# A change to a kernel

A Trainium2 kernel in Tile for eight cores. Each change is traced through the code before it is run; then its result is given, and at the end why.

## The inputs

From the reference program:

~~~python
D_MODEL = 1024
BATCH = 1
SEQ = 256
DEPTH = 1
DIFF_HEADS = D_MODEL // 256
DIFF_QK_DIM = 64
DIFF_V_DIM = 2 * DIFF_QK_DIM
DIFF_WIDTH = DIFF_HEADS * DIFF_V_DIM
MOBA_HEADS = D_MODEL // 128
MOBA_HEAD_DIM = 64
MOBA_WIDTH = MOBA_HEADS * MOBA_HEAD_DIM
MOBA_BLOCK = 256
MOBA_TOPK = 3
MIX_WIDTH = DIFF_WIDTH + MOBA_WIDTH
Q_BLOCK = 128
DIFF_QK_COLS = DIFF_HEADS * 2 * DIFF_QK_DIM
IN_COLS = 2 * DIFF_QK_COLS + DIFF_WIDTH + 3 * MOBA_WIDTH
REL_BUCKETS = 32
REL_MAX_DIST = 128
N_BIAS_COLS = 2 * DIFF_HEADS + MOBA_HEADS
PEER_HEADS = 8
PEER_NKEYS = 128
PEER_N_EXPERTS = PEER_NKEYS * PEER_NKEYS
PEER_KEY_DIM = 128
PEER_TOPK = 16
PEER_CHUNK = 128
NORM_EPS = 1e-6
NEG_INF = -1e30
kernel_name = 'hymba_diffattn_moba_peer_block'
_drawn_inputs = setup_float32
def setup_float32(seed: int = 0) -> dict:
    key = jax.random.key(0)
    ks = jax.random.split(key, 18)
    D = D_MODEL
    f32 = jnp.float32
    nrm = lambda k, shape, s: jax.random.normal(k, shape, f32) * s
    return {
        'x': nrm(ks[0], (BATCH, SEQ, D), 1.0),
        'c': nrm(ks[1], (BATCH, D), 1.0),
        'rel_bias': nrm(ks[2], (REL_BUCKETS, N_BIAS_COLS), 0.5),
        'w_ada': nrm(ks[3], (DEPTH, D, 6 * D), D ** -0.5),
        'b_ada': nrm(ks[4], (DEPTH, 6 * D), 0.02),
        'norm1_g': 1.0 + nrm(ks[5], (DEPTH, D), 0.05),
        'w_in': nrm(ks[6], (DEPTH, D, IN_COLS), D ** -0.5),
        'diff_lambda': nrm(ks[7], (DEPTH, 4, DIFF_QK_DIM), 0.1),
        'diff_subln_g': 1.0 + nrm(ks[8], (DEPTH, DIFF_V_DIM), 0.05),
        'w_out': nrm(ks[9], (DEPTH, MIX_WIDTH, D), MIX_WIDTH ** -0.5),
        'norm2_g': 1.0 + nrm(ks[10], (DEPTH, D), 0.05),
        'peer_wq': nrm(ks[11], (DEPTH, D, PEER_HEADS * 2 * PEER_KEY_DIM), D ** -0.5),
        'peer_keys': nrm(ks[12], (DEPTH, PEER_HEADS, 2, PEER_NKEYS, PEER_KEY_DIM), PEER_KEY_DIM ** -0.5),
        'peer_u': nrm(ks[13], (DEPTH, PEER_N_EXPERTS, D), D ** -0.5),
        'peer_v': nrm(ks[14], (DEPTH, PEER_N_EXPERTS, D), PEER_HEADS ** -0.5),
        'final_g': 1.0 + nrm(ks[15], (D,), 0.05),
    }
def setup_float32(seed=0):
    import zlib
    import numpy as np
    out = dict(_drawn_inputs(seed))
    spreads = {}
    factors = {}
    for name, (base, spread) in spreads.items():
        noise = np.random.default_rng([zlib.crc32(name.encode()), seed]).standard_normal(out[name].shape)
        drawn = base * np.exp(spread * noise) if base else spread * noise
        out[name] = __import__('jax').numpy.asarray(drawn.astype(out[name].dtype))
    for name, factor in factors.items():
        out[name] = (out[name] * factor).astype(out[name].dtype)
    return out
def setup_inputs():
    return {k: jnp.asarray(v).astype(jnp.bfloat16) for k, v in setup_float32(0).items()}
~~~

## The kernel

This version passes the check below. Parts that the changes do not touch are left out, as marked.

~~~python
import math
import ml_dtypes
import numpy as np
import concourse.bass as bass
from concourse import mybir
BF = mybir.dt.bfloat16
F32 = mybir.dt.float32
I32 = mybir.dt.int32
U32 = mybir.dt.uint32
U16 = mybir.dt.uint16
ALU = mybir.AluOpType
ACT = mybir.ActivationFunctionType
AX = mybir.AxisListType
EPS = 1e-6
CORES = ("core_a", "core_b", "hbm")
def input_shard_spec():
    return {
        "c": (None, CORES),
        "w_ada": (None, CORES, None),
        "w_out": (None, None, CORES),
        "peer_wq": (None, None, CORES),
        "peer_keys": (None, CORES, None, None, None),
        "peer_u": (None, CORES, None),
        "peer_v": (None, CORES, None),
        "final_g": (CORES,),
    }
def _bucket(n):
    n = np.asarray(n)
    nf = np.maximum(n, 1).astype(np.float32)
    large = 16 + (np.log(nf / np.float32(16)) / np.float32(math.log(8.0)) * np.float32(16)).astype(np.int32)
    return np.where(n < 16, n, np.minimum(large, 31))
# ... lines 32 to 53 left out
def kernel(tc, ins, outs):
    nc = tc.nc
    v, a, g, pe, sp = nc.vector, nc.scalar, nc.gpsimd, nc.tensor, nc.sync
# ... lines 57 to 61 left out
    def after(x, y):
        tc.add_manual_dep(
            x.ins, y.ins.name,
            mybir.DependencyInfo(mybir.DependencyClass.Sync, mybir.DependencyReason.DATA),
            reason="issue order of loads",
        )
    from contextlib import ExitStack
    with ExitStack() as st:
        P = st.enter_context(tc.sbuf_pool(name="sb", bufs=1))
        UP = st.enter_context(tc.sbuf_pool(name="up", bufs=4))
        PS = st.enter_context(tc.psum_pool(name="ps", bufs=1))
        DR = st.enter_context(tc.tile_pool(name="dr", bufs=1, space=bass.MemoryType.DRAM))
        shares = {"xt": "sA", "O10": "sA", "xn": "sB", "O20": "sB", "wqT": "sC", "O11": "sC",
                  "xT": "sD", "O21": "sD", "wada": "sE", "Ag": "sE", "hT": "sF", "WA0": "sF", "win": "sG", "WA1": "sG",
                  "dg": "sH", "ot0": "sH", "junk2": "sI", "ot1": "sI", "rb": "sJ", "rs2": "sJ",
                  "wq": "sK", "h2n": "sK", "wS1": "sK", "wk": "sM", "wS0": "sM",
                  "oc": "sN", "g2b": "sN", "pr": "sO", "yS0": "sO", "wo": "sP", "yS1": "sP", "spk0": "spk", "spk1": "spk", "sp20": "sp2", "sp21": "sp2"}
        def T(shape, dt, name):
            return P.tile(shape, dt, name=name, tag=shares.get(name, name))
        def mm_ps(shape=(128, 512), dt=F32):
            return PS.tile(list(shape), dt, tag="mm", bufs=4, name="mm")
        def tr_ps(shape=(128, 1024), dt=BF):
            return PS.tile(list(shape), dt, tag="tr", bufs=2, name="tr")
        E = mybir.EngineType
        st.enter_context(tc.manual_schedule(engines={E.PE, E.DVE, E.Activation, E.Pool, E.SP}))
        mp1 = T([128, 16], F32, "mp1"); mr1 = T([128, 8, 16], F32, "mr1")
        mp2 = T([128, 32], F32, "mp2"); mr2 = T([128, 8, 32], F32, "mr2")
        atT = T([128, 256], BF, "atT"); atA = T([128, 8, 256], BF, "atA")
        x1b = T([128, 256], BF, "x1b"); x1A = T([128, 8, 256], BF, "x1A")
        ssS = T([1, 256], F32, "ssS"); ssA = T([8, 256], F32, "ssA")
        eS = [T([48, 8, 16], BF, f"eS{t}") for t in range(2)]
        eR = [T([128, 3, 16], BF, f"eR{t}") for t in range(2)]
        wS = [None, None]
        wR = [T([128, 8, 16, 16], BF, f"wR{t}") for t in range(2)]
        yS = [None, None]
        yR = [T([128, 8, 128], BF, f"yR{t}") for t in range(2)]
        fS = [T([128, 66], I32, f"fS{t}") for t in range(2)]
        fR = [T([128, 8, 66], I32, f"fR{t}") for t in range(2)]
        shared = [mr1, mr2, atA, x1A, ssA, *eR, *wR, *yR, *fR]
        cc = st.enter_context(tc.collective(
            replica_groups=[list(range(8))], shared_outs=[s[:] for s in shared], sems=len(shared)))
        sem_of = {id(s): cc.sems[i] for i, s in enumerate(shared)}
        def xchg(dst, src, dst_ap=None, src_ap=None, **pat):
            s = sem_of[id(dst)]
            d = dst[:] if dst_ap is None else dst_ap
            inc = cc.remote_dma_broadcast_einops(d, src[:] if src_ap is None else src_ap, remote_sem=s, **pat)
            cc.wait_inc(s, inc, acquire=[dst[:]])
        AG = dict(repeat="R p f -> S p R f")
        blob = T([128, 640], BF, "blob")
# ... lines 111 to 113 left out
        xt = T([128, 2, 1024], BF, "xt")
        wada = T([128, 6144], BF, "wada")
        a.dma_start(out=ccol[:], in_=ins["c"].rearrange("o p -> p o"))
        a.dma_start(out=relx[0:32, :], in_=ins["rel_bias"][:, :])
        a.preload_act_table_set("natural_log_exp_and_others")
        for t in range(2):
            sp.dma_start(out=xt[:, t, :], in_=ins["x"][0, t * 128:(t + 1) * 128, :])
        sp.dma_start(out=blob[:], in_=blob_d[:, :])
        sp.dma_start(out=wada[:, 0:2048], in_=ins["w_ada"][0, :, 0:2048])
# ... lines 123 to 126 left out
        pid = sp.partition_id()
        sel = T([16, 2], BF, "sel")
        sp.dma_start(out=sel[:], in_=sel_d[bass.ds(pid, 1), :, :].rearrange("o a b -> (o a) b"))
# ... lines 130 to 132 left out
        L = {}
        def load_win(j):
            L["win", j] = sp.dma_start(out=win[:, j, :, :], in_=wview[:, :, bass.ds(cb + j * 512, 128)])
        load_win(0)
        flg = T([128, 18], F32, "flg")
        sp.dma_start(out=flg[:], in_=flags_d[bass.ds(pid, 1), :].broadcast_to([128, 18]))
        lamt = T([128, 4, 64], BF, "lamt")
        g.dma_start(out=lamt[:], in_=ins["diff_lambda"].rearrange("o a b -> o (a b)").broadcast_to([128, 256]).rearrange("p (a b) -> p a b", a=4))
        subc = T([128, 1], BF, "subc")
        g.dma_start(out=subc[:], in_=ins["diff_subln_g"].rearrange("o p -> p o"))
        idn = blob[:, 0:128]
# ... lines 144 to 152 left out
        qz = T([128, 2, 256], BF, "qz"); v.memset(qz[:], 0.0)
        warm = T([128, 512], BF, "warm"); v.memset(warm[:], 0.0)
        lnh = T([128, 1], F32, "lnh"); v.memset(lnh[:], math.log(0.5))
        def keep_clock(n):
            for _ in range(n):
                pe.matmul(PS.tile([128, 512], F32, tag="y", bufs=2, name="y")[:], warm[:, 0:128], warm[:], start=True, stop=True)
# ... lines 159 to 168 left out
        v.scalar_tensor_tensor(junk2[:], xt[:, 1, :], 1.0, xt[:, 1, :], ALU.mult, ALU.mult, accum_out=ss1[:, 1:2])
        def rstd(t, n, dst, ssum):
            a.activation(dst, ssum, ACT.Ln, bias=epsc[0:dst.shape[0], :], scale=1.0 / n)
            a.activation(dst, dst, ACT.Exp, bias=0.0, scale=-0.5)
        xn = T([128, 2, 1024], BF, "xn")
        pxt = []
        def norm_x(t):
            rstd(t, 1024, rs1[:, t:t + 1], ss1[:, t:t + 1])
            v.tensor_scalar(xn[:, t, :], xt[:, t, :], rs1[:, t:t + 1], None, ALU.mult)
        def transpose_x(t):
            pt = tr_ps()
            for k in range(8):
                pe.transpose(pt[:, k * 128:(k + 1) * 128], xn[:, t, k * 128:(k + 1) * 128], idn)
            pxt.append(pt)
        rc = T([128, 64], F32, "rc")
        m1 = T([16, 384], BF, "m1"); m2 = T([2, 384], BF, "m2")
        xT = T([128, 8, 256], BF, "xT")
        norm_x(0)
        pb = mm_ps()
        pe.matmul(pb[0:16, 0:384], relx[:], oneh, start=True, stop=True)
        a.copy(m1[:], pb[0:16, 0:384])
        norm_x(1)
        keep_clock(1)
        transpose_x(0)
        pm = mm_ps()
        for j in range(16):
            pe.matmul(pm[:, j:j + 1], wada[:, j * 128:(j + 1) * 128], cs[:], start=True, stop=True)
        a.copy(xT[:, :, 0:128], pxt[0][:].rearrange("p (k c) -> p k c", k=8))
        send1 = v.tensor_copy(mp1[:], pm[:, 0:16])
        xchg(mr1, mp1, **AG)
        transpose_x(1)
        pw2 = mm_ps()
        pe.matmul(pw2[0:2, 0:384], sel[:], m1[:], start=True, stop=True)
        a.copy(m2[:], pw2[0:2, 0:384])
        prow = mm_ps((128, 1024), BF)
        pe.transpose(prow[:, 0:64], rows[:], idn[0:64, 0:64])
        v.tensor_copy(xT[:, :, 128:256], pxt[1][:].rearrange("p (k c) -> p k c", k=8))
        v.tensor_copy(rc[:], prow[:, 0:64])
        scr = DR.tile([2 * 384], BF, name="scr")
        bt = T([128, 2, 256], BF, "bt")
        load_win(1)
        after(L["win", 1], send1)
        sp.dma_start(out=scr[:].rearrange("(m i) -> m i", m=2), in_=m2[:])
        load_win(2)
        win_ap = scr[0:767].unsqueeze(0)
        sp.dma_start(out=bt[:], in_=bass.AP(tensor=win_ap.tensor, offset=win_ap.offset, ap=[[1, 128], [384, 2], [1, 256]]))
        for q in range(2):
            c0 = 2048 + q * 2048
            sp.dma_start(out=wada[:, c0:c0 + 2048], in_=ins["w_ada"][0, :, c0:c0 + 2048])
        wq = T([128, 8, 256], BF, "wq")
        L["wq"] = sp.dma_start(out=wq[:], in_=ins["peer_wq"][0].rearrange("(k p) c -> p k c", p=128))
        keys = T([128, 2, 128], BF, "keys")
        sp.dma_start(out=keys[:], in_=ins["peer_keys"][0, 0].rearrange("s n d -> n s d"))
        wo = T([128, 8, 128], BF, "wo")
        sp.dma_start(out=wo[:], in_=ins["w_out"][0].rearrange("(k p) c -> p k c", p=128))
        xs = T([128, 2, 128], BF, "xs")
        sp.dma_start(out=xs[:], in_=ins["x"][0].rearrange("(t p) c -> p t c", p=128)[:, :, bass.ds(pid * 128, 128)])
        uview = ins["peer_u"][0].rearrange("(k p) c -> p k c", p=128)
        Uc = []
        def load_u(j):
            u = UP.tile([128, 2, 1024], BF, name="uc")
            L["u", j] = sp.dma_start(out=u[:], in_=uview[:, 2 * j:2 * j + 2, :])
            Uc.append(u)
        load_u(0)
        fgb = T([128, 128], BF, "fgb")
        g.dma_start(out=fgb[:], in_=ins["final_g"][:].unsqueeze(0).broadcast_to([128, 128]))
        mod1 = T([128, 16], F32, "mod1")
        v.tensor_reduce(mod1[:], mr1[:].rearrange("p r j -> p j r"), AX.X, ALU.add)
        v.tensor_tensor(mod1[:], mod1[:], rc[:, 0:16], ALU.add)
        gs1 = T([128, 8], F32, "gs1")
        v.scalar_tensor_tensor(gs1[:], mod1[:, 8:16], 1.0, rc[:, 48:56], ALU.add, ALU.mult)
        hT = T([128, 8, 256], BF, "hT")
        kT = T([128, 256], BF, "kT"); vt = T([128, 2, 128], BF, "vt")
        for k in range(8):
            if k in (2, 5, 7):
                a.activation(hT[:, k, :], xT[:, k, :], ACT.Identity, bias=mod1[:, k:k + 1], scale=gs1[:, k:k + 1])
            else:
                v.tensor_scalar(hT[:, k, :], xT[:, k, :], gs1[:, k:k + 1], mod1[:, k:k + 1], ALU.mult, ALU.add)
        keep_clock(2)
        pqk = [mm_ps(), mm_ps()]
        for j in range(2):
            for k in range(8):
                pe.matmul(pqk[j][:, 0:256], win[:, j, k, :], hT[:, k, :], start=(k == 0), stop=(k == 7))
        a.mul(qz[64:128, 1, :], pqk[0][64:128, 0:256], 0.125)
        a.mul(qz[0:64, 0, :], pqk[0][0:64, 0:256], 0.125)
        lprod = T([128, 2, 64], F32, "lprod"); lsum = T([128, 2], F32, "lsum")
        lv = lamt[:].rearrange("p (u w) d -> p u w d", u=2)
        v.tensor_tensor(lprod[:], lv[:, :, 0, :], lv[:, :, 1, :], ALU.mult)
        v.tensor_reduce(lsum[:], lprod[:], AX.X, ALU.add)
        a.activation(lsum[:], lsum[:], ACT.Exp)
        v.tensor_copy(kT[:], pqk[1][:, 0:256])
        pv = mm_ps()
        def v_proj(t):
            for k in range(8):
                pe.matmul(pv[:, t * 128:(t + 1) * 128], hT[:, k, t * 128:(t + 1) * 128], win[:, 2, k, :],
                          start=(k == 0), stop=(k == 7))
        v_proj(0)
        nm = T([128, 2, 2], F32, "nm"); Z = T([128, 2, 2], F32, "Z")
        pr = T([128, 2, 2, 256], BF, "pr")
        def logits(qt, m, dst):
            W = 256 if qt else 128
            pe.matmul(dst, flip, bt[:, m, 256 - W:256], start=True, stop=False)
            pe.matmul(dst, qz[:, m, qt * 128:(qt + 1) * 128], kT[:, 0:W], start=False, stop=True)
        def exps(qt, m, src):
            a.activation(pr[:, qt, m, 0:src.shape[-1]], src, ACT.Exp, bias=nm[:, qt, m:m + 1], scale=1.0,
                         accum_out=Z[:, qt, m:m + 1])
        for m in range(2):
            lg = mm_ps()
            logits(1, m, lg[:, 0:256])
            v.tensor_reduce(nm[:, 1, m:m + 1], lg[:, 0:256], AX.X, ALU.max, negate=True)
            exps(1, m, lg[:, 0:256])
        lg = mm_ps()
        lv0 = lg[:, 0:256].rearrange("p (m k) -> p m k", m=2)
        for m in range(2):
            logits(0, m, lv0[:, m, :])
        v.tensor_reduce(nm[:, 0, :], lv0, AX.X, ALU.max, negate=True)
        for m in range(2):
            exps(0, m, lv0[:, m, :])
        v_proj(1)
        v.tensor_copy(vt[:], pv[:, 0:256].rearrange("p (t c) -> p t c", t=2))
        nlam = T([128, 1], F32, "nlam")
        v.scalar_tensor_tensor(nlam[:], lsum[:, 1:2], -0.2, lsum[:, 0:1], ALU.add, ALU.subtract)
        alp = T([128, 2, 2], F32, "alp")
        av = alp[:].rearrange("p n m -> p (n m)")
        v.scalar_tensor_tensor(av, flg[:, 4:8], nlam[:], flg[:, 0:4], ALU.mult, ALU.add)
        gcol = T([128, 1], F32, "gcol")
        v.tensor_scalar(gcol[:], subc[:], 0.8, None, ALU.mult)
        v.tensor_scalar(gcol[:], gcol[:], flg[:, 8:9], flg[:, 9:10], ALU.mult, ALU.add)
        nf = T([128, 1], F32, "nf")
        v.tensor_scalar(nf[:], flg[:, 8:9], -0.5, None, ALU.mult)
        kyT = T([128, 2, 128], BF, "kyT"); wqT = T([128, 2, 1024], BF, "wqT"); wk = T([128, 8, 256], BF, "wk")
        def wq_transpose(s, eng):
            pw = tr_ps()
            for k in range(8):
                pe.transpose(pw[:, k * 128:(k + 1) * 128], wq[:, k, s * 128:(s + 1) * 128], idn)
            (a.copy if eng is a else v.tensor_copy)(wqT[:, s, :], pw[:])
        def key_transpose():
            pky = mm_ps((128, 1024), BF)
            for s in range(2):
                pe.transpose(pky[:, s * 128:(s + 1) * 128], keys[:, s, :], idn)
            a.copy(kyT[:], pky[:, 0:256].rearrange("p (s n) -> p s n", s=2))
        def wk_fold(kk, eng):
            pw = PS.tile([128, 512], F32, tag="y", bufs=2, name="y")
            for k in range(2 * kk, 2 * kk + 2):
                for s in range(2):
                    o = (k - 2 * kk) * 256 + s * 128
                    pe.matmul(pw[:, o:o + 128], wqT[:, s, k * 128:(k + 1) * 128], kyT[:, s, :], start=True, stop=True)
            (a.copy if eng is a else v.tensor_copy)(wk[:, 2 * kk:2 * kk + 2, :].rearrange("p k c -> p (k c)"), pw[:])
        UT = T([128, 16, 8, 128], BF, "UT")
        def u_transpose(e, eng, early=False):
            pu = PS.tile([128, 1024], BF, tag="y", bufs=2, name="yt") if early else tr_ps()
            for k in range(8):
                pe.transpose(pu[:, k * 128:(k + 1) * 128], Uc[e // 2][:, e % 2, k * 128:(k + 1) * 128], idn)
            (a.copy if eng is a else v.tensor_copy)(UT[:, e, :, :].rearrange("p k c -> p (k c)"), pu[:])
        rz = T([128, 2, 2], F32, "rz")
        cf = T([128, 2, 2, 2], F32, "cf")
        pT = T([128, 6, 128], BF, "pT")
        po = {}
        oc = T([128, 2, 2, 2, 64], F32, "oc")
        oa = T([128, 2, 128], F32, "oa")
        ocv = oc[:].rearrange("p t n m c -> p t n (m c)")
        so = T([128, 2], F32, "so")
        order = {1: [(0, 0), (0, 1), (1, 0), (1, 1)], 0: [(0, 0), (1, 0)]}
        pps = {}
        def p_transpose(qt):
            pp = tr_ps()
            for i, (n, kt) in enumerate(order[qt]):
                pe.transpose(pp[:, i * 128:(i + 1) * 128], pr[:, qt, n, kt * 128:(kt + 1) * 128], idn)
            o, w = (0, 4) if qt else (4, 2)
            (v.tensor_copy if qt else a.copy)(pT[:, o:o + w, :], pp[:, 0:w * 128].rearrange("p (i c) -> p i c", i=w))
        def coef(qt):
            v.reciprocal(rz[:, qt, :], Z[:, qt, :])
            v.tensor_tensor(cf[:, qt, :, :], rz[:, qt, :].unsqueeze(2).broadcast_to([128, 2, 2]), alp[:], ALU.mult)
        def p_v(qt):
            base = 0 if qt else 4
            po[qt] = mm_ps()
            pov = po[qt][:, 0:256].rearrange("p (n c) -> p n c", n=2)
            for n in range(2):
                its = [(base + i, kt) for i, (n_, kt) in enumerate(order[qt]) if n_ == n]
                for j, (i, kt) in enumerate(its):
                    pe.matmul(pov[:, n, :], pT[:, i, :], vt[:, kt, :], start=(j == 0), stop=(j == len(its) - 1))
        def mix_o(qt):
            v.tensor_tensor(oc[:, qt].rearrange("p n m c -> p (n m) c"),
                            po[qt][:, 0:256].rearrange("p (x c) -> p x c", c=64),
                            cf[:, qt].rearrange("p n m -> p (n m)").unsqueeze(2).broadcast_to([128, 4, 64]), ALU.mult)
            v.tensor_tensor(oa[:, qt, :], ocv[:, qt, 0, :], ocv[:, qt, 1, :], ALU.add)
            v.scalar_tensor_tensor(junk[:, qt * 128:(qt + 1) * 128], oa[:, qt, :], 1.0, oa[:, qt, :], ALU.mult, ALU.mult,
                                   accum_out=so[:, qt:qt + 1])
        p_transpose(1)
        p_transpose(0)
# ... lines 359 to 362 left out
        p_v(0)
        mix_o(0)
        pm2 = mm_ps()
        for j in range(32):
            pe.matmul(pm2[:, j:j + 1], wada[:, (16 + j) * 128:(17 + j) * 128], cs[:], start=True, stop=True)
        v.tensor_copy(mp2[:], pm2[:, 0:32])
        xchg(mr2, mp2, **AG)
        xsT = T([128, 256], F32, "xsT")
        pxs = mm_ps((128, 1024), BF)
        keep_clock(3)
        for t in range(2):
            pe.transpose(pxs[:, t * 128:(t + 1) * 128], xs[:, t, :], idn)
        a.activation(so[:], so[:], ACT.Ln, bias=epsc[:], scale=1.0 / 128)
        a.activation(so[:], so[:], ACT.Exp, bias=0.0, scale=nf[:])
        on = T([128, 2, 128], BF, "on")
        pon = tr_ps()
        for t in range(2):
            v.tensor_scalar(on[:, t, :], oa[:, t, :], so[:, t:t + 1], None, ALU.mult)
            pe.transpose(pon[:, t * 128:(t + 1) * 128], on[:, t, :], idn)
        send2 = v.tensor_scalar(atT[:], pon[:, 0:256], gcol[:], None, ALU.mult)
        xchg(atA, atT, **AG)
        load_u(1)
        after(L["u", 1], send2)
        load_u(2)
        key_transpose()
        wq_transpose(0, a)
        wq_transpose(1, a)
        mod2 = T([128, 32], F32, "mod2")
        v.tensor_reduce(mod2[:], mr2[:].rearrange("p r j -> p j r"), AX.X, ALU.add)
        v.tensor_tensor(mod2[:], mod2[:], rc[:, 16:48], ALU.add)
        gs2 = T([128, 8], F32, "gs2")
        v.scalar_tensor_tensor(gs2[:], mod2[:, 16:24], 1.0, rc[:, 56:64], ALU.add, ALU.mult)
        sh2 = mod2[:, 8:16]
        sh2b = T([128, 8], BF, "sh2b")
        own8 = T([128, 2, 8], F32, "own8"); own = T([128, 2], F32, "own")
        v.tensor_tensor(own8[:, 0, :], mod2[:, 0:8], flg[:, 10:18], ALU.mult)
        v.tensor_tensor(own8[:, 1, :], gs2[:], flg[:, 10:18], ALU.mult)
        v.tensor_reduce(own[:], own8[:], AX.X, ALU.add)
        g1o, gs2o = own[:, 0:1], own[:, 1:2]
        g12 = T([128, 1], F32, "g12")
        v.tensor_tensor(g12[:], g1o, gs2o, ALU.mult)
        v.tensor_copy(xsT[:], pxs[:, 0:256])
        xsg = T([128, 256], F32, "xsg")
        v.tensor_scalar(xsg[:], xsT[:], gs2o, None, ALU.mult)
        v.tensor_copy(sh2b[:], sh2)
        px = mm_ps()
        for s in range(8):
            kc = (s % 2) * 4 + s // 2
            pe.matmul(px[:, 0:256], wo[:, kc, :], atA[:, s, :], start=(s == 0), stop=(s == 7))
        x1f = T([128, 256], F32, "x1f"); sq = T([128, 256], BF, "sq")
        v.scalar_tensor_tensor(x1b[:], px[:, 0:256], g12[:], xsg[:], ALU.mult, ALU.add)
        xchg(x1A, x1b, **AG)
        v.scalar_tensor_tensor(x1f[:], px[:, 0:256], g1o, xsT[:], ALU.mult, ALU.add)
        wk_fold(0, a)
        wk_fold(1, a)
        a.activation(sq[:], x1f[:], ACT.Square)
        wk_fold(2, v)
        pss = mm_ps()
        pe.matmul(pss[0:1, 0:256], onc[:, 0:1], sq[:], start=True, stop=True)
        wk_fold(3, a)
        swk = T([1, 256], BF, "swk")
        psw = mm_ps()
        for k in range(8):
            pe.matmul(psw[0:1, 0:256], sh2b[:, k:k + 1], wk[:, k, :], start=(k == 0), stop=(k == 7))
        send4 = v.tensor_copy(ssS[:], pss[0:1, 0:256])
        xchg(ssA, ssS, repeat="R p f -> S (R p) f")
        a.copy(swk[:], psw[0:1, 0:256])
        u_transpose(0, v)
        u_transpose(1, a)
        idf = T([128, 128], F32, "idf"); v.tensor_copy(idf[:], idn)
        load_u(3)
        after(L["u", 3], send4)
        load_u(4)
        V = T([128, 16, 1024], BF, "V")
        vview = ins["peer_v"][0].rearrange("(k p) c -> p k c", p=128)
        prev = [L["u", 4]]
        def load_v(j):
            L["v", j] = sp.dma_start(out=V[:, 2 * j:2 * j + 2, :], in_=vview[:, 2 * j:2 * j + 2, :])
            after(L["v", j], prev[-1])
            prev.append(L["v", j])
        load_v(0)
        load_v(1)
        for j in range(5, 8):
            load_u(j)
            load_v(j - 3)
        for j in range(5, 8):
            load_v(j)
        g2b = T([128, 1024], BF, "g2b")
        dg = T([128, 8, 128], BF, "dg")
        for k in range(8):
            g.tensor_scalar(dg[:, k, :], idn, mod2[:, 24 + k:25 + k], None, ALU.mult)
        prs = mm_ps()
        pe.matmul(prs[:, 0:256], on8[:], ssA[:], start=True, stop=True)
        prc = mm_ps()
        for t in range(2):
            pe.matmul(prc[:, t:t + 1], ssA[:, t * 128:(t + 1) * 128], on8[:, 0:1], start=True, stop=True)
        lnr = T([128, 256], F32, "lnr"); rs2 = T([128, 256], BF, "rs2")
        std = T([1, 256], BF, "std")
        a.activation(lnr[:], prs[:, 0:256], ACT.Ln, bias=epsc[:], scale=1.0 / 1024)
        a.activation(rs2[:], lnr[:], ACT.Exp, bias=0.0, scale=-0.5)
        a.activation(std[:], lnr[0:1, :], ACT.Exp, bias=0.0, scale=0.5)
        rsh = T([128, 2], F32, "rsh")
        a.activation(rsh[:], prc[:, 0:2], ACT.Ln, bias=epsc[:], scale=1.0 / 1024)
        a.activation(rsh[:], rsh[:], ACT.Exp, bias=lnh[:], scale=-0.5)
        ps_s = [mm_ps(), mm_ps()]
        for t in range(2):
            for k in range(8):
# ... lines 470 to 482 left out
        NCD = 60
# ... lines 484 to 547 left out
        def build_o(t):
            O1 = T([128, 128, 16], BF, f"O1{t}"); O2 = T([128, 128, 16], BF, f"O2{t}")
            Os[t] = (O1, O2)
            def bc(q):
                return eR[t][:, q, :].unsqueeze(1).broadcast_to([128, 128, 16])
            v.tensor_tensor(O2[:], iof[:], bc(1), ALU.is_equal)
            v.tensor_tensor(O2[:], O2[:], bc(2), ALU.mult)
            v.tensor_tensor(O1[:], iof[:], bc(0), ALU.is_equal)
        def build_w(t, eng):
            O1, O2 = Os[t]
            wS[t] = T([128, 8, 16, 16], BF, f"wS{t}")
            wv = wS[t][:].rearrange("p c a j -> p (c a) j")
            for b in range(4):
                pw = PS.tile([128, 512], F32, tag="y", bufs=2, name="y")
                for j in range(4):
                    pe.matmul(pw[:, j * 128:(j + 1) * 128], O2[:, :, 4 * b + j], O1[:, :, 4 * b + j], start=True, stop=True)
                src = pw[:].rearrange("p (j i) -> p i j", j=4)
                (a.copy if eng is a else v.tensor_copy)(wv[:, :, 4 * b:4 * b + 4], src)
                if b < 3:
                    yield
            xchg(wR[t], wS[t], dst_ap=wR[t][:].rearrange("p c a j -> p c (a j)"),
                 src_ap=wS[t][:].rearrange("p c a j -> p c (a j)"), rearrange="R p S f -> S p R f")
        Ag = T([128, 16, 256], BF, "Ag")
        def u_part(e):
            pu = mm_ps()
            for k in range(8):
                pe.matmul(pu[:, 0:256], UT[:, e, k, :], h2T[:, k, :], start=(k == 0), stop=(k == 7))
            a.activation(Ag[:, e, :], pu[:, 0:256], ACT.Gelu)
        r0, r1 = route(0), route(1)
        w0, w1 = build_w(0, a), build_w(1, v)
        def unit(e):
            if e + 3 < 16:
                u_transpose(e + 3, a)
            u_part(e)
        def done(gen):
            for _ in gen:
                pass
        def gate_row(hh):
            pg = mm_ps()
            pe.matmul(pg[:], onc[:], dg[:, 4 * hh:4 * hh + 4, :].rearrange("p k c -> p (k c)"), start=True, stop=True)
            a.copy(g2b[:, hh * 512:(hh + 1) * 512], pg[:])
        u_transpose(2, a)
        next(r0)
        unit(0)
        unit(1)
        next(r0)
        next(r1)
        next(r0)
        for e in range(2, 6):
            unit(e)
        next(r1)
        next(r0)
        done(r0)
        unit(6)
        gate_row(0)
        unit(7)
        next(r1)
        unit(8)
        gate_row(1)
        unit(9)
        next(r1)
        done(r1)
        build_o(0)
        build_o(1)
        unit(10)
        unit(11)
        next(w0)
        next(w0)
        unit(12)
        next(w0)
        unit(13)
        done(w0)
        unit(14)
        next(w1)
        next(w1)
        unit(15)
        next(w1)
        done(w1)
        WA = [T([128, 16, 128], BF, f"WA{t}") for t in range(2)]
        py = {}
        a.preload_act_table_set("natural_log_exp_and_others")
        def weigh(t):
            for q in range(4):
                es = slice(4 * q, 4 * q + 4)
                v.tensor_tensor(WA[t][:, es, :].rearrange("p e (c j) -> p e c j", c=8),
                                Ag[:, es, t * 128:(t + 1) * 128].rearrange("p e (c j) -> p e c j", c=8),
                                wR[t][:, :, es, :].rearrange("p c e j -> p e c j"), ALU.mult)
        def v_part(t, c0, n):
            if c0 == 0:
                yS[t] = T([128, 8, 128], BF, f"yS{t}")
            if t == 0:
                p = PS.tile([128, 512], F32, tag="y", bufs=2, name="y")
            else:
                p = tr_ps((128, 512), F32)
            for e in range(16):
                pe.matmul(p[:, 0:n], WA[t][:, e, :], V[:, e, c0:c0 + n], start=(e == 0), stop=(e == 15))
            v.tensor_tensor(yS[t][:].rearrange("p c d -> p (c d)")[:, c0:c0 + n], p[:, 0:n], g2b[:, c0:c0 + n], ALU.mult)
        p2s = {}
        def sum_x(t):
            p2s[t] = mm_ps()
            pe.matmul(p2s[t][:, 0:128], x1f[:, t * 128:(t + 1) * 128], idf[:], start=True, stop=False)
        def sum_y(t):
            p2 = p2s[t]
            for s in range(8):
                pe.matmul(p2[:, 0:128], idn, yR[t][:, s, :], start=False, stop=(s == 7))
            a.activation(junk[:, 0:128], p2[:, 0:128], ACT.Square, accum_out=fS[t][:, 64:65].bitcast(F32))
            v.tensor_tensor(fS[t][:].bitcast(BF)[:, 0:128], p2[:, 0:128], fgb[:], ALU.mult)
            xchg(fR[t], fS[t], **AG)
        def finish(t):
            tot = T([128, 1], F32, f"tot{t}")
            v.tensor_reduce(tot[:], fR[t][:].bitcast(F32)[:, :, 64:65].rearrange("p r o -> p o r"), AX.X, ALU.add)
            a.activation(tot[:], tot[:], ACT.Ln, bias=epsc[:], scale=1.0 / 1024)
            a.activation(tot[:], tot[:], ACT.Exp, bias=0.0, scale=-0.5)
            ot = T([128, 8, 128], BF, f"ot{t}")
            v.tensor_scalar(ot[:], fR[t][:].bitcast(BF)[:, :, 0:128], tot[:], None, ALU.mult)
            sp.dma_start(out=out[0, t * 128:(t + 1) * 128, :], in_=ot[:].rearrange("p r d -> p (r d)"))
        for t in range(2):
            v.memset(fS[t][:, 65:66], 0)
        weigh(0)
        weigh(1)
        v_part(0, 0, 512)
        v_part(0, 512, 512)
        xchg(yR[0], yS[0], rearrange="R p S f -> S p R f")
        sum_x(0)
        sum_x(1)
        v_part(1, 0, 512)
        sum_y(0)
        v_part(1, 512, 256)
        v_part(1, 768, 256)
        xchg(yR[1], yS[1], rearrange="R p S f -> S p R f")
        finish(0)
        sum_y(1)
        finish(1)
~~~

## The check

Each version is built for the chip and then run in the instruction-level simulator with its race detector on. The run must end, and the outputs must be finite and agree with the reference within bounds. A version can fail by a data race, a semaphore race, a deadlock, NaN or inf, wrong values, a read of memory that it has not written, or a refusal by the build. The simulator fills memory that was never written with NaN and refuses most reads of bytes that still belong to an earlier tile. Tile gives a tile its slot at its first write; tiles of one tag take their slots in the order in which the code first writes them, while other ready work may be reordered; a deadlock over slots is found when the kernel is built.

## Change 1, to the kernel above

~~~diff
--- before.py
+++ after.py
@@ -85,7 +85,8 @@
         E = mybir.EngineType
         st.enter_context(tc.manual_schedule(engines={E.PE, E.DVE, E.Activation, E.Pool, E.SP}))
         mp1 = T([128, 16], F32, "mp1"); mr1 = T([128, 8, 16], F32, "mr1")
-        mp2 = T([128, 32], F32, "mp2"); mr2 = T([128, 8, 32], F32, "mr2")
+        mp2 = T([128, 24], F32, "mp2"); mr2 = T([128, 8, 24], F32, "mr2")
+        mp3 = T([128, 8], F32, "mp3"); mr3 = T([128, 8, 8], F32, "mr3")
         atT = T([128, 256], BF, "atT"); atA = T([128, 8, 256], BF, "atA")
         x1b = T([128, 256], BF, "x1b"); x1A = T([128, 8, 256], BF, "x1A")
         ssS = T([1, 256], F32, "ssS"); ssA = T([8, 256], F32, "ssA")
@@ -97,7 +98,7 @@
         yR = [T([128, 8, 128], BF, f"yR{t}") for t in range(2)]
         fS = [T([128, 66], I32, f"fS{t}") for t in range(2)]
         fR = [T([128, 8, 66], I32, f"fR{t}") for t in range(2)]
-        shared = [mr1, mr2, atA, x1A, ssA, *eR, *wR, *yR, *fR]
+        shared = [mr1, mr2, mr3, atA, x1A, ssA, *eR, *wR, *yR, *fR]
         cc = st.enter_context(tc.collective(
             replica_groups=[list(range(8))], shared_outs=[s[:] for s in shared], sems=len(shared)))
         sem_of = {id(s): cc.sems[i] for i, s in enumerate(shared)}
@@ -196,33 +197,24 @@
         a.copy(xT[:, :, 0:128], pxt[0][:].rearrange("p (k c) -> p k c", k=8))
         send1 = v.tensor_copy(mp1[:], pm[:, 0:16])
         xchg(mr1, mp1, **AG)
-        transpose_x(1)
         pw2 = mm_ps()
         pe.matmul(pw2[0:2, 0:384], sel[:], m1[:], start=True, stop=True)
-        a.copy(m2[:], pw2[0:2, 0:384])
         prow = mm_ps((128, 1024), BF)
         pe.transpose(prow[:, 0:64], rows[:], idn[0:64, 0:64])
+        transpose_x(1)
+        v.tensor_copy(m2[:], pw2[0:2, 0:384])
+        v.tensor_copy(rc[:], prow[:, 0:64])
         v.tensor_copy(xT[:, :, 128:256], pxt[1][:].rearrange("p (k c) -> p k c", k=8))
-        v.tensor_copy(rc[:], prow[:, 0:64])
         scr = DR.tile([2 * 384], BF, name="scr")
         bt = T([128, 2, 256], BF, "bt")
+        sp.dma_start(out=scr[:].rearrange("(m i) -> m i", m=2), in_=m2[:])
         load_win(1)
         after(L["win", 1], send1)
-        sp.dma_start(out=scr[:].rearrange("(m i) -> m i", m=2), in_=m2[:])
-        load_win(2)
         win_ap = scr[0:767].unsqueeze(0)
         sp.dma_start(out=bt[:], in_=bass.AP(tensor=win_ap.tensor, offset=win_ap.offset, ap=[[1, 128], [384, 2], [1, 256]]))
-        for q in range(2):
-            c0 = 2048 + q * 2048
-            sp.dma_start(out=wada[:, c0:c0 + 2048], in_=ins["w_ada"][0, :, c0:c0 + 2048])
-        wq = T([128, 8, 256], BF, "wq")
-        L["wq"] = sp.dma_start(out=wq[:], in_=ins["peer_wq"][0].rearrange("(k p) c -> p k c", p=128))
-        keys = T([128, 2, 128], BF, "keys")
-        sp.dma_start(out=keys[:], in_=ins["peer_keys"][0, 0].rearrange("s n d -> n s d"))
-        wo = T([128, 8, 128], BF, "wo")
-        sp.dma_start(out=wo[:], in_=ins["w_out"][0].rearrange("(k p) c -> p k c", p=128))
-        xs = T([128, 2, 128], BF, "xs")
-        sp.dma_start(out=xs[:], in_=ins["x"][0].rearrange("(t p) c -> p t c", p=128)[:, :, bass.ds(pid * 128, 128)])
+        load_win(2)
+        for c0, c1 in ((2048, 4096), (4096, 5120)):
+            sp.dma_start(out=wada[:, c0:c1], in_=ins["w_ada"][0, :, c0:c1])
         uview = ins["peer_u"][0].rearrange("(k p) c -> p k c", p=128)
         Uc = []
         def load_u(j):
@@ -230,6 +222,14 @@
             L["u", j] = sp.dma_start(out=u[:], in_=uview[:, 2 * j:2 * j + 2, :])
             Uc.append(u)
         load_u(0)
+        xs = T([128, 2, 128], BF, "xs")
+        sp.dma_start(out=xs[:], in_=ins["x"][0].rearrange("(t p) c -> p t c", p=128)[:, :, bass.ds(pid * 128, 128)])
+        wq = T([128, 8, 256], BF, "wq")
+        L["wq"] = sp.dma_start(out=wq[:], in_=ins["peer_wq"][0].rearrange("(k p) c -> p k c", p=128))
+        keys = T([128, 2, 128], BF, "keys")
+        sp.dma_start(out=keys[:], in_=ins["peer_keys"][0, 0].rearrange("s n d -> n s d"))
+        wo = T([128, 8, 128], BF, "wo")
+        sp.dma_start(out=wo[:], in_=ins["w_out"][0].rearrange("(k p) c -> p k c", p=128))
         fgb = T([128, 128], BF, "fgb")
         g.dma_start(out=fgb[:], in_=ins["final_g"][:].unsqueeze(0).broadcast_to([128, 128]))
         mod1 = T([128, 16], F32, "mod1")
@@ -246,23 +246,32 @@
                 v.tensor_scalar(hT[:, k, :], xT[:, k, :], gs1[:, k:k + 1], mod1[:, k:k + 1], ALU.mult, ALU.add)
         keep_clock(2)
         pqk = [mm_ps(), mm_ps()]
-        for j in range(2):
-            for k in range(8):
+        for k in (0, 1, 3, 2, 4, 6, 5, 7):
+            for j in range(2):
                 pe.matmul(pqk[j][:, 0:256], win[:, j, k, :], hT[:, k, :], start=(k == 0), stop=(k == 7))
-        a.mul(qz[64:128, 1, :], pqk[0][64:128, 0:256], 0.125)
-        a.mul(qz[0:64, 0, :], pqk[0][0:64, 0:256], 0.125)
         lprod = T([128, 2, 64], F32, "lprod"); lsum = T([128, 2], F32, "lsum")
         lv = lamt[:].rearrange("p (u w) d -> p u w d", u=2)
         v.tensor_tensor(lprod[:], lv[:, :, 0, :], lv[:, :, 1, :], ALU.mult)
         v.tensor_reduce(lsum[:], lprod[:], AX.X, ALU.add)
         a.activation(lsum[:], lsum[:], ACT.Exp)
+        nlam = T([128, 1], F32, "nlam")
+        v.scalar_tensor_tensor(nlam[:], lsum[:, 1:2], -0.2, lsum[:, 0:1], ALU.add, ALU.subtract)
+        alp = T([128, 2, 2], F32, "alp")
+        av = alp[:].rearrange("p n m -> p (n m)")
+        v.scalar_tensor_tensor(av, flg[:, 4:8], nlam[:], flg[:, 0:4], ALU.mult, ALU.add)
+        gcol = T([128, 1], F32, "gcol")
+        v.tensor_scalar(gcol[:], subc[:], 0.8, None, ALU.mult)
+        v.tensor_scalar(gcol[:], gcol[:], flg[:, 8:9], flg[:, 9:10], ALU.mult, ALU.add)
+        nf = T([128, 1], F32, "nf")
+        v.tensor_scalar(nf[:], flg[:, 8:9], -0.5, None, ALU.mult)
+        a.mul(qz[64:128, 1, :], pqk[0][64:128, 0:256], 0.125)
+        a.mul(qz[0:64, 0, :], pqk[0][0:64, 0:256], 0.125)
         v.tensor_copy(kT[:], pqk[1][:, 0:256])
         pv = mm_ps()
         def v_proj(t):
             for k in range(8):
                 pe.matmul(pv[:, t * 128:(t + 1) * 128], hT[:, k, t * 128:(t + 1) * 128], win[:, 2, k, :],
                           start=(k == 0), stop=(k == 7))
-        v_proj(0)
         nm = T([128, 2, 2], F32, "nm"); Z = T([128, 2, 2], F32, "Z")
         pr = T([128, 2, 2, 256], BF, "pr")
         def logits(qt, m, dst):
@@ -284,18 +293,9 @@
         v.tensor_reduce(nm[:, 0, :], lv0, AX.X, ALU.max, negate=True)
         for m in range(2):
             exps(0, m, lv0[:, m, :])
+        v_proj(0)
         v_proj(1)
         v.tensor_copy(vt[:], pv[:, 0:256].rearrange("p (t c) -> p t c", t=2))
-        nlam = T([128, 1], F32, "nlam")
-        v.scalar_tensor_tensor(nlam[:], lsum[:, 1:2], -0.2, lsum[:, 0:1], ALU.add, ALU.subtract)
-        alp = T([128, 2, 2], F32, "alp")
-        av = alp[:].rearrange("p n m -> p (n m)")
-        v.scalar_tensor_tensor(av, flg[:, 4:8], nlam[:], flg[:, 0:4], ALU.mult, ALU.add)
-        gcol = T([128, 1], F32, "gcol")
-        v.tensor_scalar(gcol[:], subc[:], 0.8, None, ALU.mult)
-        v.tensor_scalar(gcol[:], gcol[:], flg[:, 8:9], flg[:, 9:10], ALU.mult, ALU.add)
-        nf = T([128, 1], F32, "nf")
-        v.tensor_scalar(nf[:], flg[:, 8:9], -0.5, None, ALU.mult)
         kyT = T([128, 2, 128], BF, "kyT"); wqT = T([128, 2, 1024], BF, "wqT"); wk = T([128, 8, 256], BF, "wk")
         def wq_transpose(s, eng):
             pw = tr_ps()
@@ -319,7 +319,11 @@
             pu = PS.tile([128, 1024], BF, tag="y", bufs=2, name="yt") if early else tr_ps()
             for k in range(8):
                 pe.transpose(pu[:, k * 128:(k + 1) * 128], Uc[e // 2][:, e % 2, k * 128:(k + 1) * 128], idn)
-            (a.copy if eng is a else v.tensor_copy)(UT[:, e, :, :].rearrange("p k c -> p (k c)"), pu[:])
+            dst = UT[:, e, :, :].rearrange("p k c -> p (k c)")
+            if eng is None:
+                return dst, pu
+            (a.copy if eng is a else v.tensor_copy)(dst, pu[:])
+        early = []
         rz = T([128, 2, 2], F32, "rz")
         cf = T([128, 2, 2, 2], F32, "cf")
         pT = T([128, 6, 128], BF, "pT")
@@ -363,22 +367,25 @@
         p_v(0)
         mix_o(0)
         pm2 = mm_ps()
-        for j in range(32):
+        for j in range(24):
             pe.matmul(pm2[:, j:j + 1], wada[:, (16 + j) * 128:(17 + j) * 128], cs[:], start=True, stop=True)
-        v.tensor_copy(mp2[:], pm2[:, 0:32])
+        v.tensor_copy(mp2[:], pm2[:, 0:24])
         xchg(mr2, mp2, **AG)
         xsT = T([128, 256], F32, "xsT")
         pxs = mm_ps((128, 1024), BF)
-        keep_clock(3)
-        for t in range(2):
-            pe.transpose(pxs[:, t * 128:(t + 1) * 128], xs[:, t, :], idn)
+        for e in range(2):
+            early.append(u_transpose(e, None, True))
+        keep_clock(2)
         a.activation(so[:], so[:], ACT.Ln, bias=epsc[:], scale=1.0 / 128)
         a.activation(so[:], so[:], ACT.Exp, bias=0.0, scale=nf[:])
         on = T([128, 2, 128], BF, "on")
         pon = tr_ps()
+        v.tensor_scalar(on[:, 0, :], oa[:, 0, :], so[:, 0:1], None, ALU.mult)
+        a.activation(on[:, 1, :], oa[:, 1, :], ACT.Copy, bias=0.0, scale=so[:, 1:2])
         for t in range(2):
-            v.tensor_scalar(on[:, t, :], oa[:, t, :], so[:, t:t + 1], None, ALU.mult)
             pe.transpose(pon[:, t * 128:(t + 1) * 128], on[:, t, :], idn)
+        for t in range(2):
+            pe.transpose(pxs[:, t * 128:(t + 1) * 128], xs[:, t, :], idn)
         send2 = v.tensor_scalar(atT[:], pon[:, 0:256], gcol[:], None, ALU.mult)
         xchg(atA, atT, **AG)
         load_u(1)
@@ -387,9 +394,12 @@
         key_transpose()
         wq_transpose(0, a)
         wq_transpose(1, a)
-        mod2 = T([128, 32], F32, "mod2")
+        for dst, pu in early:
+            a.copy(dst, pu[:])
+        keep_clock(2)
+        mod2 = T([128, 24], F32, "mod2")
         v.tensor_reduce(mod2[:], mr2[:].rearrange("p r j -> p j r"), AX.X, ALU.add)
-        v.tensor_tensor(mod2[:], mod2[:], rc[:, 16:48], ALU.add)
+        v.tensor_tensor(mod2[:], mod2[:], rc[:, 16:40], ALU.add)
         gs2 = T([128, 8], F32, "gs2")
         v.scalar_tensor_tensor(gs2[:], mod2[:, 16:24], 1.0, rc[:, 56:64], ALU.add, ALU.mult)
         sh2 = mod2[:, 8:16]
@@ -413,44 +423,43 @@
         v.scalar_tensor_tensor(x1b[:], px[:, 0:256], g12[:], xsg[:], ALU.mult, ALU.add)
         xchg(x1A, x1b, **AG)
         v.scalar_tensor_tensor(x1f[:], px[:, 0:256], g1o, xsT[:], ALU.mult, ALU.add)
+        a.activation(sq[:], x1f[:], ACT.Square)
         wk_fold(0, a)
         wk_fold(1, a)
-        a.activation(sq[:], x1f[:], ACT.Square)
-        wk_fold(2, v)
         pss = mm_ps()
         pe.matmul(pss[0:1, 0:256], onc[:, 0:1], sq[:], start=True, stop=True)
-        wk_fold(3, a)
+        send4 = v.tensor_copy(ssS[:], pss[0:1, 0:256])
+        xchg(ssA, ssS, repeat="R p f -> S (R p) f")
+        wk_fold(2, v)
+        wk_fold(3, v)
         swk = T([1, 256], BF, "swk")
         psw = mm_ps()
         for k in range(8):
             pe.matmul(psw[0:1, 0:256], sh2b[:, k:k + 1], wk[:, k, :], start=(k == 0), stop=(k == 7))
-        send4 = v.tensor_copy(ssS[:], pss[0:1, 0:256])
-        xchg(ssA, ssS, repeat="R p f -> S (R p) f")
         a.copy(swk[:], psw[0:1, 0:256])
-        u_transpose(0, v)
-        u_transpose(1, a)
         idf = T([128, 128], F32, "idf"); v.tensor_copy(idf[:], idn)
         load_u(3)
         after(L["u", 3], send4)
+        sp.dma_start(out=wada[:, 5120:6144], in_=ins["w_ada"][0, :, 5120:6144])
         load_u(4)
         V = T([128, 16, 1024], BF, "V")
         vview = ins["peer_v"][0].rearrange("(k p) c -> p k c", p=128)
-        prev = [L["u", 4]]
+        prev = [L["u", 3], L["u", 4]]
         def load_v(j):
             L["v", j] = sp.dma_start(out=V[:, 2 * j:2 * j + 2, :], in_=vview[:, 2 * j:2 * j + 2, :])
-            after(L["v", j], prev[-1])
+            after(L["v", j], prev[-2])
             prev.append(L["v", j])
         load_v(0)
         load_v(1)
         for j in range(5, 8):
             load_u(j)
+            prev.append(L["u", j])
             load_v(j - 3)
         for j in range(5, 8):
             load_v(j)
         g2b = T([128, 1024], BF, "g2b")
         dg = T([128, 8, 128], BF, "dg")
-        for k in range(8):
-            g.tensor_scalar(dg[:, k, :], idn, mod2[:, 24 + k:25 + k], None, ALU.mult)
+        mod3 = T([128, 8], F32, "mod3")
         prs = mm_ps()
         pe.matmul(prs[:, 0:256], on8[:], ssA[:], start=True, stop=True)
         prc = mm_ps()
@@ -573,11 +582,18 @@
             for k in range(8):
                 pe.matmul(pu[:, 0:256], UT[:, e, k, :], h2T[:, k, :], start=(k == 0), stop=(k == 7))
             a.activation(Ag[:, e, :], pu[:, 0:256], ACT.Gelu)
+        WA = [T([128, 16, 128], BF, f"WA{t}") for t in range(2)]
+        def weigh(t, q0=0, q1=4):
+            for q in range(q0, q1):
+                es = slice(4 * q, 4 * q + 4)
+                v.tensor_tensor(WA[t][:, es, :].rearrange("p e (c j) -> p e c j", c=8),
+                                Ag[:, es, t * 128:(t + 1) * 128].rearrange("p e (c j) -> p e c j", c=8),
+                                wR[t][:, :, es, :].rearrange("p c e j -> p e c j"), ALU.mult)
         r0, r1 = route(0), route(1)
         w0, w1 = build_w(0, a), build_w(1, v)
         def unit(e):
-            if e + 3 < 16:
-                u_transpose(e + 3, a)
+            if e + 5 < 16:
+                u_transpose(e + 5, a)
             u_part(e)
         def done(gen):
             for _ in gen:
@@ -588,50 +604,56 @@
             a.copy(g2b[:, hh * 512:(hh + 1) * 512], pg[:])
         u_transpose(2, a)
         next(r0)
+        u_transpose(3, a)
+        u_transpose(4, a)
         unit(0)
         unit(1)
+        pm3 = mm_ps()
+        for j in range(8):
+            pe.matmul(pm3[:, j:j + 1], wada[:, (40 + j) * 128:(41 + j) * 128], cs[:], start=True, stop=True)
+        a.copy(mp3[:], pm3[:, 0:8])
+        xchg(mr3, mp3, **AG)
         next(r0)
         next(r1)
         next(r0)
         for e in range(2, 6):
             unit(e)
+        v.tensor_reduce(mod3[:], mr3[:].rearrange("p r j -> p j r"), AX.X, ALU.add)
+        v.tensor_tensor(mod3[:], mod3[:], rc[:, 40:48], ALU.add)
+        for k in range(8):
+            g.tensor_scalar(dg[:, k, :], idn, mod3[:, k:k + 1], None, ALU.mult)
         next(r1)
         next(r0)
         done(r0)
         unit(6)
-        gate_row(0)
         unit(7)
         next(r1)
         unit(8)
-        gate_row(1)
         unit(9)
         next(r1)
         done(r1)
         build_o(0)
         build_o(1)
-        unit(10)
-        unit(11)
         next(w0)
         next(w0)
+        unit(10)
+        next(w0)
+        done(w0)
+        unit(11)
+        gate_row(0)
         unit(12)
-        next(w0)
+        gate_row(1)
         unit(13)
-        done(w0)
-        unit(14)
         next(w1)
         next(w1)
-        unit(15)
+        unit(14)
+        weigh(0, 0, 3)
         next(w1)
         done(w1)
-        WA = [T([128, 16, 128], BF, f"WA{t}") for t in range(2)]
+        unit(15)
+        weigh(0, 3, 4)
         py = {}
         a.preload_act_table_set("natural_log_exp_and_others")
-        def weigh(t):
-            for q in range(4):
-                es = slice(4 * q, 4 * q + 4)
-                v.tensor_tensor(WA[t][:, es, :].rearrange("p e (c j) -> p e c j", c=8),
-                                Ag[:, es, t * 128:(t + 1) * 128].rearrange("p e (c j) -> p e c j", c=8),
-                                wR[t][:, :, es, :].rearrange("p c e j -> p e c j"), ALU.mult)
         def v_part(t, c0, n):
             if c0 == 0:
                 yS[t] = T([128, 8, 128], BF, f"yS{t}")
@@ -663,7 +685,6 @@
             sp.dma_start(out=out[0, t * 128:(t + 1) * 128, :], in_=ot[:].rearrange("p r d -> p (r d)"))
         for t in range(2):
             v.memset(fS[t][:, 65:66], 0)
-        weigh(0)
         weigh(1)
         v_part(0, 0, 512)
         v_part(0, 512, 512)
@@ -673,8 +694,8 @@
         v_part(1, 0, 512)
         sum_y(0)
         v_part(1, 512, 256)
+        finish(0)
         v_part(1, 768, 256)
         xchg(yR[1], yS[1], rearrange="R p S f -> S p R f")
-        finish(0)
         sum_y(1)
         finish(1)
~~~

### Trace

1. Hunks, in order.
- `mp2`/`mr2` shrink to 24 columns; new `mp3` [128,8] and `mr3` [128,8,8]; `mr3` joins `shared`, so one more semaphore.
- Prologue: `transpose_x(1)` (tag tr) moves after `pw2` and `prow` (tag mm); the `m2` copy moves to the vector engine; the SP loads are reordered; `wada` columns 5120:6144 load later.
- q/k projection: k order (0,1,3,2,4,6,5,7) with j inside; the small `nlam`, `alp`, `gcol`, `nf` block moves up; `v_proj(0)` moves down.
- `u_transpose` may return `(dst, pu)` with no copy. Two early calls with tag y follow `pm2`; `keep_clock(3)` becomes `keep_clock(2)`; the `pxs` transposes move after `pon`; half of `on` goes to the scalar engine.
- The early copies come after `wq_transpose(1, a)`, followed by a further `keep_clock(2)`; `mod2` has 24 columns.
- `sq`, `wk_fold` and the `ssS` send are reordered; the load chain uses `prev[-2]`; `dg` waits for `mod3`.
- Main loop: transposes run five ahead, `pm3` and the third exchange follow `unit(1)`, `weigh` is split, `finish(0)` moves up.

2. Exchange shapes. `mod2` uses `rc[:, 16:40]`, 24 columns, matching `pm2[:, 0:24]` from wada blocks 16 to 39. `mod3` uses `rc[:, 40:48]` with wada blocks 40 to 47, columns 5120 to 6143. The early loads cover 2048:5120, and block 39 ends at 5120. `sem_of` is built from the same list with `sems=len(shared)`, so each destination keeps its own semaphore. The sums agree.

3. q/k projection. Can interleaving j=0 and j=1 break accumulation? `pqk = [mm_ps(), mm_ps()]` gives two tiles of 128x512 F32, 2 KiB each, so separate banks. The PSUM page of the Trainium skill states that `first_mm` clears only the bank holding the output. The first k is 0 (start) and the last is 7 (stop), for each j. That closes it.

4. Moved small operands. `nlam` reads `lsum` after the Exp on it; `alp` reads `flg`, loaded at the start; `gcol` reads `subc`. All writers precede in the code. `on[:, 1, :]` is written by a scalar-engine Copy with a [128,1] scale `so[:, 1:2]`, an operand form that engine takes; `so` is complete after the two activations. No fault here.

5. The early transposes. `pu = PS.tile([128, 1024], BF, tag="y", bufs=2, name="yt") if early else tr_ps()`. 1024 bf16 are 2048 bytes, one bank. With e=0 and e=1 both y slots are taken: e=0 holds one, e=1 the other. Both read `Uc[0]`, loaded by `load_u(0)`, whose two row blocks are e=0 and e=1, so the data exists.

6. When are those slots returned? A tile is released after all its accessors. The last accessor of each is `a.copy(dst, pu[:])` in `for dst, pu in early:`, because the call passed `eng=None` and returned before any copy. No other line copies them.

7. What asks for tag y in between? The very next line: `keep_clock(2)`. Its body is `pe.matmul(PS.tile([128, 512], F32, tag="y", bufs=2, name="y")[:], warm..., start=True, stop=True)`. Same tag y, same two slots. The first of these matmuls is the third first-write on y since the early tiles began, so it needs the slot of e=0, hence the copy of e=0.

8. Could the copy run before that matmul? The context sets `tc.manual_schedule(engines={E.PE, E.DVE, E.Activation, E.Pool, E.SP})`, so each engine keeps the written order. On the scalar engine, in order after the early calls: `so` Ln, `so` Exp, `on[:, 1, :]`, then `a.copy(kyT[:], pky...)` in `key_transpose()`, then two copies to `wqT`, then the early copies. The `kyT` copy reads `pky`, written by `pe.transpose(pky..., keys...)`.

9. On the tensor engine, in order: early e=0, early e=1, `keep_clock` matmul 1, matmul 2, the `pon` transposes, the `pxs` transposes, the `pky` transposes, the wq transposes. So the chain is: clock matmul 1 waits for the copy of e=0; that copy stands behind the `kyT` copy on the scalar queue; the `kyT` copy waits for the `pky` transposes; these stand behind clock matmul 1 on the tensor queue. That is a closed cycle.

10. Can another slot break it? PSUM offers 8 banks per partition; tags mm 4, tr 2 and y 2 fill all 8, and a tag's tiles use only its own `bufs`. The printed earlier y tiles belong to `keep_clock(1)` and `keep_clock(2)` and do not add a slot; they are already released, as nothing reads them. Lines 359 to 362, left out, precede the early calls and cannot return these two tiles, whose only readers are the late copies. The cycle stands on printed lines. The second `keep_clock(2)`, after the early copies, would be harmless by itself.

11. The base text had no such problem: `keep_clock(3)` stood alone with no held y tiles, and `u_transpose(0, v)` copied at once from a tr tile.

12. Remaining: `Ag` shares tag sE with `wada`. `unit(0)` writes `Ag[:, 0, :]` before the `pm3` matmuls, which read `wada[:, 5120:6144]`. The slot of `wada` is free only after `pm3`. The scalar engine then stalls at the gelu of `unit(0)` until the tensor engine has passed `unit(1)` and `pm3`. `unit(1)` needs one tr slot for `u_transpose(6)` and one mm slot; `u_transpose(5)` is copied before the gelu. `pm3` needs a third mm slot while the `pu` tiles of units 0 and 1 are still unread. Whether `ps_s` still holds the other slots depends on `route`, which is left out, so a second stall is possible but not decided here.

13. Load chain. `prev = [L["u", 3], L["u", 4]]` with `prev[-2]` makes each V load depend on an earlier load only, and all are on SP in order. No backward edge arises. `load_u(4)` reuses the slot of `Uc[0]` (bufs 4), freed by the early transposes, which precede the clock matmul.

14. Later moves. `gate_row` reads `dg`, written after `mod3`, and both stand before `gate_row(0)`. `weigh(0, 0, 3)` reads `Ag` rows 0 to 11 after `unit(14)` and `wR[0]` after `done(w0)` issued its exchange. These hold, but come after the cycle.

15. Weighing: the cycle of steps 7 to 9 holds on every schedule, since tensor and scalar order are fixed by the manual schedule, and it is met first. The stall of step 12 is only possible. The forecast is a deadlock over the slots of tag y, expected to be found at build.

Verdict before the run: it deadlocks (chance of passing: 3 in 100).

### Result

The version deadlocked.

~~~text
concourse.bass_interp.DeadlockException: Deadlock detected!
Tile y_467 (needed by I-468, InstMatmult from kernel.py::159) is waiting for a slot of tag 'y' (without tag= or offset=, a tile's tag is its name) of pool 'ps' (bufs=2); all of that tag's slots are held by yt_449, yt_458.
If the tiles on a line above must be live at the same time, raise bufs= for their tag or give some of them another tag.
Core 0, ins I-470, InstMatmult from kernel.py::159 deadlocked waiting for instruction I-468, InstMatmult from kernel.py::159 to start in instruction I-470
Core 0, ins I-477, InstMatmult from kernel.py::386 deadlocked waiting for instruction I-470, InstMatmult from kernel.py::159 to start in instruction I-477
Core 0, ins I-478, InstMatmult from kernel.py::386 deadlocked waiting for instruction I-477, InstMatmult from kernel.py::386 to start in instruction I-478
Core 0, ins I-479, InstMatmult from kernel.py::388 deadlocked waiting for instruction I-478, InstMatmult from kernel.py::386 to start in instruction I-479
Core 0, ins I-480, InstMatmult from kernel.py::388 deadlocked waiting for instruction I-479, InstMatmult from kernel.py::388 to start in instruction I-480
Core 0, ins I-481, InstTensorScalarPtr from kernel.py::389 deadlocked waiting for instruction I-477, InstMatmult from kernel.py::386 to complete in instruction I-481
Core 0, ins I-481, InstTensorScalarPtr from kernel.py::389 deadlocked waiting for instruction I-478, InstMatmult from kernel.py::386 to complete in instruction I-481
Core 0, ins I-482, InstRemoteDMABroadcastHostgenTriggerAnt from kernel.py::108 deadlocked waiting for instruction I-481, InstTensorScalarPtr from kernel.py::389 to complete in instruction I-482
Core 0, ins I-483, InstRemoteWaitInc from kernel.py::109 deadlocked waiting for instruction I-482, InstRemoteDMABroadcastHostgenTriggerAnt from kernel.py::108 to complete in instruction I-483
Core 0, ins I-485, InstDMACopy from kernel.py::222 deadlo
~~~

## Trying a fix

Steps 7 to 9 found this fault: I-468 is the first clock matmul (line 159), y_467 its tile, and yt_449 and yt_458 are the two early tiles. Lines 386 to 389 stand behind it. Running `keep_clock(2)` first suffices. Step 12's `pm3` block moves before `unit(0)` too, against a similar wait.

~~~diff
--- before.py
+++ after.py
@@ -374,7 +374,7 @@
         xsT = T([128, 256], F32, "xsT")
         pxs = mm_ps((128, 1024), BF)
+        keep_clock(2)
         for e in range(2):
             early.append(u_transpose(e, None, True))
-        keep_clock(2)
         a.activation(so[:], so[:], ACT.Ln, bias=epsc[:], scale=1.0 / 128)
         a.activation(so[:], so[:], ACT.Exp, bias=0.0, scale=nf[:])
@@ -607,6 +607,4 @@
         u_transpose(3, a)
         u_transpose(4, a)
-        unit(0)
-        unit(1)
         pm3 = mm_ps()
         for j in range(8):
@@ -614,4 +612,6 @@
         a.copy(mp3[:], pm3[:, 0:8])
         xchg(mr3, mp3, **AG)
+        unit(0)
+        unit(1)
         next(r0)
         next(r1)
~~~

The clock tiles have no reader, so both y slots return before the early transposes. The next y tiles follow the early copies in code, and those copies need only earlier tensor work. With `pm3` first, `wada` is read out before `Ag` is written, and even with both `ps_s` tiles held the mm tag needs three slots there. What remains is a second fault in the left-out route lines or in the many other moves. Chance of passing: 85 in 100.

The patched version passed the check.

The run confirms the patch as a whole and tests neither hunk alone; it was not run on a chip. Moving `keep_clock(2)` cures the fault and keeps the deferred copies, but leaves no clock matmuls between the early transposes and the `pon` transposes. The `pm3` move is a precaution: whether its old place deadlocks depends on the left-out `route`, as does the forecast's "needs three slots there". It puts the tensor work of `unit(0)` and `unit(1)` behind the wait for the late `wada` load.

## Why change 1 failed

The deciding rule comes from the message, together with the code's written order: a tile of a tag waits until a slot of that tag is free, and under `manual_schedule` nothing behind the waiting instruction on its engine can go first.

The earlier kernel had no held y tile at this point, since `u_transpose(0, v)` came later, took a tr tile and copied it at once.

On a chip. The build stops while the instructions are being ordered, so no program exists and nothing reaches a chip.

The trace in hindsight. Steps 6 to 9 decided it, and they hold: copies deferred past a clock matmul, two slots, and the closed cycle between the scalar and tensor queues. The message confirms the tag, both holders and the waiter; the scalar half is read from the code.

Step 10 reached past the unprinted lines 359 to 362 by reasoning that the held tiles have only late readers; the two named holders agree. Step 12 left open a second stall at `pm3`, resting on the unprinted `route`. The patched version moves `pm3` before `unit(0)`, so its pass does not decide whether the order of the change would have deadlocked. The lines of steps 13 and 14 are kept in it, and it passed.

To carry over. When a change defers the copy that frees a PSUM tile, count the tag's slots against every later first write of that tag placed before the copy, helper matmuls such as `keep_clock` included, and follow both engines' written order to see whether the copy can be reached.
